# A change to a kernel

A Trainium2 kernel in Tile. Each change is traced through the code before it is run; then its result is given, and at the end why.

## The inputs

From the reference program:

~~~python
D_MODEL = 1024
BATCH = 1
SEQ = 1024
DEPTH = 1
DEC_BATCH = 1
DEC_SEQ = 32
PAST_LEN = 1024
CHUNK = 64
D_MIX = D_MODEL
D_CONV = D_MIX // 2
CONV_WIDTH = 31
CONV_BUF = CONV_WIDTH - 1
D_HGRN = D_MIX - D_CONV
HGRN_HEADS = 4
HGRN_DK = D_HGRN // HGRN_HEADS
HGRN_DV = D_HGRN // HGRN_HEADS
D_IN = 2 * D_CONV + 4 * D_HGRN
SPLITS = (D_CONV, 2 * D_CONV, 2 * D_CONV + D_HGRN, 2 * D_CONV + 2 * D_HGRN, 2 * D_CONV + 3 * D_HGRN)
N_MEM = 256
MEM_HEADS = 4
MEM_HEAD_DIM = D_MODEL // MEM_HEADS
D_FF = 2816
EPS = 1e-6
kernel_name = 'hymba_conformer_hgrn2_streaming_step'
_first_inputs = setup_inputs
~~~

The reference program's inputs, by name, type and shape:

~~~text
x_prompt: float32 [1, 1024, 1024]
x_sample: float32 [1, 32, 1024]
mem_prompt: float32 [1, 256, 1024]
state_conv: float32 [1, 1, 30, 512]
state_hgrn: float32 [1, 1, 4, 128, 128]
cache_mem_k: float32 [1, 1, 256, 4, 256]
cache_mem_v: float32 [1, 1, 256, 4, 256]
ffn1_norm: float32 [1, 1024]
ffn1_w_gate: float32 [1, 1024, 2816]
ffn1_w_up: float32 [1, 1024, 2816]
ffn1_w_down: float32 [1, 2816, 1024]
mix_norm: float32 [1, 1024]
w_in: float32 [1, 1024, 3072]
conv_dw: float32 [1, 31, 512]
conv_dw_b: float32 [1, 512]
conv_ln_g: float32 [1, 512]
conv_ln_b: float32 [1, 512]
hgrn_lb: float32 [2, 512]
hgrn_norm: float32 [1, 4, 128]
w_out: float32 [1, 1024, 1024]
mem_norm: float32 [1, 1024]
mem_wk: float32 [1, 1024, 1024]
mem_wv: float32 [1, 1024, 1024]
xattn_norm: float32 [1, 1024]
xattn_wq: float32 [1, 1024, 1024]
xattn_wo: float32 [1, 1024, 1024]
ffn2_norm: float32 [1, 1024]
ffn2_w_gate: float32 [1, 1024, 2816]
ffn2_w_up: float32 [1, 1024, 2816]
ffn2_w_down: float32 [1, 2816, 1024]
final_norm: float32 [1024]
~~~

## The kernel

This version passes the check below. Parts that the changes do not touch are left out, as marked.

~~~python
from contextlib import ExitStack
import concourse.bass as bass
import concourse.tile as tile
from concourse import mybir
from concourse.masks import make_identity
from concourse._compat import with_exitstack
F32 = mybir.dt.float32
F32R = mybir.dt.float32r
I32 = mybir.dt.int32
AF = mybir.ActivationFunctionType
ALU = mybir.AluOpType
AX = mybir.AxisListType
# ... lines 13 to 16 left out
KT = D // P
# ... lines 18 to 21 left out
NF = DFF // P
TH = 528
QB = TH // 2
KH = KT // 2
# ... lines 26 to 32 left out
NCT = DC // P
# ... lines 34 to 36 left out
BLK = ((0, 384), (384, 384), (768, 288))
# ... lines 38 to 45 left out
WARM = 12
BACK = 4
GATE = 1
AHEAD = 4
NJ = NF // 2
NM2 = KT // 2
# ... lines 52 to 57 stand in the diff
ORDERED = {mybir.EngineType.DVE, mybir.EngineType.PE}
@with_exitstack
def trunk(ctx: ExitStack, tc: tile.TileContext, a: dict, o: list):
    nc = tc.nc
    act, dve, pool, pe = nc.scalar, nc.vector, nc.gpsimd, nc.tensor
    (y_p, y_s, ncv_p, nhg_p, nmk, nmv, ncv_s, nhg_s) = o
    const = ctx.enter_context(tc.tile_pool(name="const", bufs=1))
    wpool = ctx.enter_context(tc.tile_pool(name="wpool", bufs=3))
    psum = {}
    dram = ctx.enter_context(tc.tile_pool(name="dram", bufs=1, space=DRAM))
# ... lines 68 to 92 left out
        for nm, n in part:
# ... lines 94 to 104 left out
    def other_vectors(sp):
# ... lines 106 to 121 left out
        dve.tensor_tensor(dd[:, 0, :], l0, mx, ALU.subtract)
        dve.tensor_tensor(dd[:, 1, :], l1, mx, ALU.subtract)
# ... lines 124 to 127 left out
        dve.tensor_scalar(noml, lb, 1.0, None, ALU.subtract)
# ... lines 129 to 134 left out
    def unit(src, d1):
        units.append((src, d1))
# ... lines 137 to 139 left out
    fast = set()
    def fetch():
        j = state["dma"]
        src, d1 = units[j]
# ... lines 144 to 153 left out
    def splits(n):
        return state["split"] < min(n, len(units)) and state["split"] not in fast
# ... lines 156 to 162 left out
    def w_now(i):
        while state["split"] <= i:
            split()
        return wsplit.pop(i)
    def split():
# ... lines 168 to 171 left out
        src, d1 = units[j]
        w = src.shape[1] * src.shape[2]
        hi = wpool.tile([P, 1024], F32R, tag="whi", name=f"whi{j}")[:, :w]
        lo = wpool.tile([P, 1024], F32R, tag="wlo", name=f"wlo{j}")[:, :w]
        act.activation(hi, t[:, :w], AF.Copy)
        dve.tensor_tensor(lo, t[:, :w], f32(hi), ALU.subtract)
        wsplit[j] = (hi.rearrange("p (a b) -> p a b", a=d1), lo.rearrange("p (a b) -> p a b", a=d1))
        state["split"] += 1
    def mm3(outs, lh, ll, rh, rl, start, stop):
        n = len(outs)
        for b in range(n):
            pe.matmul(outs[b], lh, rh[b], start=start, stop=False)
            pe.matmul(outs[b], lh, rl[b], start=False, stop=False)
        for b in range(n):
            pe.matmul(outs[b], ll, rh[b], start=False, stop=stop)
    side = []
    def bg(gen, rate=1.0, start=False):
        job = [gen, rate, 0.0]
        if start:
            next(gen)
        side.append(job)
        return job
    def tick():
        for job in list(side):
            job[2] += job[1]
            while job[2] >= 1.0:
                job[2] -= 1.0
                try:
                    next(job[0])
                except StopIteration:
                    side.remove(job)
                    break
    def drain(job):
        if job in side:
            for _ in job[0]:
                pass
            side.remove(job)
# ... lines 209 to 211 left out
    def chain_after(job, gen):
        while job in side:
            yield
        yield from gen
    def proj_steps(w, mcol, rhs, ks, name, by_block=False):
        hi, lo = w
        pt = [bank(f"{name}_{b}") for b in range(3)]
        outs = [pt[b][:, :BLK[b][1]] for b in range(3)]
        def steps():
            for bs in ((0,), (1,), (2,)) if by_block else ((0, 1, 2),):
                for i, (kw, kx) in enumerate(ks):
                    rr = [rhs(kx, b) for b in bs]
                    mm3([outs[b] for b in bs], hi[:, kw, mcol:mcol + P], lo[:, kw, mcol:mcol + P],
                        [x[0] for x in rr], [x[1] for x in rr], i == 0, i == len(ks) - 1)
                    yield
        return outs, steps()
# ... lines 228 to 242 left out
    def split_to(hi, lo, src, g=None):
        if g is None:
            act.activation(hi, src, AF.Copy)
            dve.tensor_tensor(lo, src, f32(hi), ALU.subtract)
        else:
            act.activation(hi, src, AF.Copy, scale=g)
            dve.scalar_tensor_tensor(lo, src, g, f32(hi), ALU.mult, ALU.subtract)
    def split_x(x, m, nm, sl=slice(0, T)):
# ... lines 251 to 266 left out
    def col_sums(src, width, pc, c0=0):
# ... lines 268 to 276 left out
    def diags(cs, c0, w):
        out, at_ = [], c0
        for c, o in cs:
# ... lines 280 to 284 left out
            out.append((dg[:, skip:skip + n], at_ - c0, n))
# ... lines 286 to 303 left out
    DORDER = ("a11", "s1", "s2", "s3", "a22", "s4", "a12")
    DSRC = {"a11": ((0, 0),), "s1": ((0, 1), (0, 0)), "s2": ((1, 1),), "s3": ((1, 1), (0, 1)), "a22": ((1, 0),),
            "s4": ((1, 1),), "a12": ((1, 0),)}
    def kp(w, c0, n):
        return w[0].rearrange("(k p) n -> p k n", p=P)[:, :, c0:c0 + n]
    def ffn_units(pre):
        up = []
# ... lines 311 to 317 stand in the diff
        for nm in DORDER:
            for u in range(NU):
                ids = []
                for r, c in DSRC[nm]:
                    parts, i, end = [], u * KT, min((u + 1) * KT, NJ * NM2)
                    while i < end:
                        mp, j = divmod(i, NJ)
                        n = min(end - i, NJ - j)
                        parts.append((i - u * KT, wd[r][:, j:j + n, (c * NM2 + mp) * P:(c * NM2 + mp + 1) * P]))
                        i += n
                    ids.append(unit(parts, end - u * KT))
                down[nm, u] = ids
                fast.update(ids)
        return up, down
    plan1 = ffn_units("ffn1")
    u_mem = {}
    for nm in ("mem_wk", "mem_wv"):
# ... lines 335 to 356 left out
    ORDER = ("a11", "s2", "s3", "a12", "s1", "a22", "s4")
    ORDER1 = ("a11", "a22", "a12", "s1", "s2", "s3", "s4")
    hd = dram.tile([len(DORDER), NJ, P, TH], F32, name="hd")
# ... lines 360 to 366 left out
    class Left:
        OWN = ("a11", "a12", "a22")
        LENT = {"s2": (0, 0), "s3": (KH, 0), "s1": (0, 1), "s4": (KH, 1)}
        def __init__(self, lp):
            self.lp, self.made, self.whole = lp, {}, set()
            self.slots = [(nm, k) for nm in ("a11", "s2", "s3", "s1", "a12", "s4")
                          for k in range(2 if nm == "a12" else KH)]
        def at(self, nm, k):
            if (nm, k) not in self.made:
                if nm in self.OWN:
                    t = own(self.lp, self.OWN.index(nm) * KH + k, [P, 2, TH], F32R, nm)
# ... lines 378 to 382 left out
        def put(self, nm, k, src):
# ... lines 384 to 386 left out
            dve.tensor_tensor(t[:, 1], src, f32(t[:, 0]), ALU.subtract)
            if k == KH - 1:
                self.whole.add(nm)
    class Blocks:
        def __init__(self, up, tp):
            self.gen, self.tp, self.made = self.make(up), tp, []
        def block(self, src):
            n = len(self.made)
            if n % 2 == 0:
                self.hi = wpool.tile([P, 1024], F32R, tag="whi", name="vhi")
                self.lo = wpool.tile([P, 1024], F32R, tag="wlo", name="vlo")
            sl = slice(n % 2 * 512, n % 2 * 512 + 512)
            hi, lo = self.hi[:, sl], self.lo[:, sl]
            act.activation(hi, src, AF.Copy)
            dve.tensor_tensor(lo, src, f32(hi), ALU.subtract)
            self.made.append((hi.rearrange("p (k n) -> p k n", k=KH), lo.rearrange("p (k n) -> p k n", k=KH)))
        def make(self, up):
            for i, (ja, jb) in enumerate(up):
                while state["dma"] < min(jb + 3, len(units)):
                    fetch()
                ra, rb = wraw.pop(ja), wraw.pop(jb)
                state["split"] = jb + 1
                b = {"a11": ra[:, :512], "a12": ra[:, 512:], "s4": rb[:, 512:]}
                b12, b22 = rb[:, :512], rb[:, 512:]
                def diff(nm, x, y):
                    b[nm] = self.tp.tile([P, 512], F32, tag="wt", name=f"b_{nm}", bufs=3)
                    dve.tensor_tensor(b[nm], x, y, ALU.subtract)
                for nm in ORDER if i else ORDER1:
                    if nm in ("s2", "a22") and "s1" not in b:
                        diff("s1", b12, b["a11"])
                        diff("s2", b22, b["s1"])
                    if nm == "a22":
                        diff("a22", b["s2"], b["a12"])
                    if nm == "s3":
                        diff("s3", b22, b12)
                    self.block(b[nm])
                    yield
        def ready(self, n):
            while len(self.made) < n and next(self.gen, 0) is None:
                pass
    class Hidden:
        def __init__(self, left, rp):
            self.left, self.rp, self.raw, self.nl, self.ns = left, rp, {}, 0, 0
            self.n = len(DORDER) * NJ
        def load(self, n):
            while self.nl < min(n, self.n, self.ns + HRAW):
                t = self.raw[self.nl] = self.rp.tile([P, TH], F32, tag="hraw", name="hraw", bufs=HRAW)
                nc.sync.dma_start(out=t, in_=hd[self.nl // NJ, self.nl % NJ])
                self.nl += 1
        def place(self, n):
            return self.left.at(*self.left.slots[n % (2 * NJ)])
        def split(self, n):
            while self.ns < min(n, self.n):
                self.load(self.ns + HRAW)
                t, s = self.raw.pop(self.ns), self.place(self.ns)
                self.ns += 1
                split_to(s[:, 0], s[:, 1], t)
            self.load(self.ns + HRAW)
    class DownBlocks:
        def __init__(self, down, lp):
            self.gen, self.lp, self.made = self.make(down), lp, []
        def make(self, down):
            keep = {}
            for nm in DORDER:
                for u in range(NU):
# ... lines 452 to 458 left out
                    if nm == "s1":
                        keep[u] = own(self.lp, 6 + u, [P, 2 * TH], F32, "keep")[:, :n * P]
                        dve.tensor_tensor(keep[u], raw[0], raw[1], ALU.subtract)
                        src = keep[u]
                    elif nm == "s2":
                        dve.tensor_tensor(keep[u], raw[0], keep[u], ALU.subtract)
                        src = keep[u]
                    elif nm == "s3":
                        dve.tensor_tensor(src, raw[0], raw[1], ALU.subtract)
                    elif nm == "a22":
                        dve.tensor_tensor(keep[u], keep[u], raw[0], ALU.subtract)
                        src = keep[u]
                    hi = wpool.tile([P, 1024], F32R, tag="whi", name="vhi")[:, :n * P]
                    lo = wpool.tile([P, 1024], F32R, tag="wlo", name="vlo")[:, :n * P]
                    act.activation(hi, src, AF.Copy)
                    dve.tensor_tensor(lo, src, f32(hi), ALU.subtract)
                    self.made.append((hi.rearrange("p (k n) -> p k n", k=n), lo.rearrange("p (k n) -> p k n", k=n)))
                    yield
        def ready(self, n):
            while len(self.made) < n and next(self.gen, 0) is None:
                pass
# ... lines 480 to 496 stand in the diff
                pe.matmul(outs[u], hi[:, k, :], A[:, 1, k, q], start=False, stop=False)
            for u in range(2):
# ... lines 499 to 510 stand in the diff
            for o, (tu, ru) in zip(outs, parts):
                if side:
# ... lines 513 to 524 stand in the diff
            def comb(nm, x, y, op, t=None):
                h[nm] = t if t is not None else self.tile(1)
                dve.tensor_tensor(h[nm], h[x], h[y], op)
                self.send(nm, j, h[nm])
            for b, nm in (((0, 0), "a11"), ((0, 1), "a12"), ((1, 1), "a22")):
                if key == b:
                    self.send(nm, j, h[key])
            if "s1" not in h and all(b in h for b in ((0, 0), (1, 0), (1, 1))):
                comb("s1", (1, 0), (1, 1), ALU.add)
                comb("s3", (0, 0), (1, 0), ALU.subtract, h[1, 0])
                comb("s2", "s1", (0, 0), ALU.subtract)
            if "s2" in h and (0, 1) in h:
                comb("s4", (0, 1), "s2", ALU.subtract)
                del self.h[j]
        def product(self, v, nm, pt, start=True):
            blocks = self.blocks
            blocks.ready(v + 1 + AHEAD)
            hi, lo = blocks.made[v]
            blocks.made[v] = None
            for k in range(KH):
                l = self.left.at(nm, k)
                kw = {"skip_group_check": True} if not start else {}
                for u in range(2):
                    o, q = pt[:, u, :QB], slice(u * QB, (u + 1) * QB)
                    pe.matmul(o, hi[:, k, :], l[:, 0, q], start=start and k == 0, stop=False, **kw)
                    pe.matmul(o, hi[:, k, :], l[:, 1, q], start=False, stop=False, **kw)
                for u in range(2):
                    o, q = pt[:, u, :QB], slice(u * QB, (u + 1) * QB)
                    pe.matmul(o, lo[:, k, :], l[:, 0, q], start=False, stop=k == KH - 1, **kw)
# ... lines 554 to 562 stand in the diff
                    if side == 0:
                        self.g[key] = t = t if t is not None else self.tile()
                        act.activation(t, src, AF.Silu)
                    else:
                        dve.tensor_tensor(self.g[key], self.g[key], src, ALU.mult)
# ... lines 568 to 573 stand in the diff
                        dve.tensor_tensor(c, t["u3"], B["s1"], ALU.add)
                        done((1, 1), c)
                    if "a22" in B and (1, 0) not in t and (1, 1) in t:
                        c = t[1, 0] = t["u3"]
                        dve.tensor_tensor(c, c, B["a22"], ALU.subtract)
                        done((1, 0), c)
                for nm in order:
# ... lines 581 to 594 stand in the diff
                        B[nm] = pt[:, :, :QB]
                        self.product(v, nm, pt)
                        if nm == "a11":
                            B1 = pt
                            t["p1"] = self.tile(side)
                            act.activation(t["p1"], B[nm], AF.Copy)
                        elif nm == "s2":
                            dve.tensor_tensor(t["p1"], t["p1"], B[nm], ALU.add)
                        elif nm == "s3":
                            t["u3"] = self.tile(side)
                            dve.tensor_tensor(t["u3"], t["p1"], B[nm], ALU.add)
                            rest()
                        elif nm == "a22" and order is ORDER1:
                            c = self.tile(side)
                            act.activation(c, B[nm], AF.Copy)
                            B[nm] = c
                        else:
                            B0 = pt if nm == "s1" else B0
# ... lines 613 to 618 stand in the diff
            xs = x[:, k, half(hf)]
            dve.scalar_tensor_tensor(xs, xs, gcol(gain, k), r_t[:, half(hf)], ALU.mult, ALU.mult)
        def puts(*todo):
            last = None
            for nm, k, src in todo:
                g = left.put(nm, k, src)
# ... lines 625 to 631 left out
        def add(dst, p_, q, op):
            dve.tensor_tensor(dst, p_, q, op)
# ... lines 634 to 636 left out
        yield from puts(*[("a11", k, x[:, k, h0]) for k in range(KH)])
        while "own" not in free:
            yield
        yield from puts(*[("a12", k, x[:, KH + k, h0]) for k in range(KH)])
        for k in range(KT):
            norm_x(k, 1)
            yield
        yield from puts(*[("a22", k, x[:, KH + k, h1]) for k in range(KH)])
# ... lines 645 to 650 stand in the diff
            yield
            add(x[:, KH + k, h0], x[:, KH + k, h0], x[:, k, h0], ALU.subtract)
            yield
        todo = [("s1", KH, h1, 1), ("s2", 0, h0, 0), ("s3", 0, h1, 0), ("s4", KH, h0, 1)]
        while todo:
            job = next((j for j in todo if j[3] in free), None)
# ... lines 657 to 663 stand in the diff
    def down_phase(hid, blocks, x, up_, last):
        U = [up_.tile([P, 2, QB], F32, name=f"u{mp}") for mp in range(NM2)]
        def load_x(m, hf):
            nc.sync.dma_start(out=x[:, m, half(hf)], in_=xd[m, :, half(hf)])
        def add(m, hf, p_, by=0.5):
            xs = pair(x[:, m, half(hf)])
            dve.scalar_tensor_tensor(xs, p_, by, xs, ALU.mult, ALU.add)
        def take(nm, mp, p_):
            u, m, n = U[mp], mp, mp + NM2
            if nm == "a11":
                act.activation(u, p_, AF.Copy)
                add(m, 0, p_)
            elif nm == "s1":
                add(n, 1, p_)
                add(n, 0, p_)
            elif nm == "s2":
                dve.tensor_tensor(u, u, p_, ALU.add)
                add(n, 0, u)
            elif nm == "s3":
                dve.tensor_tensor(u, u, p_, ALU.add)
                add(m, 1, u)
                add(n, 1, u)
                last(n, 1)
            elif nm == "a22":
                add(m, 1, p_, -0.5)
                last(m, 1)
            elif nm == "s4":
                add(n, 0, p_)
                last(n, 0)
            else:
                add(m, 0, p_)
                last(m, 0)
        loads = {"a11": lambda mp: ((mp, 0), (mp + NM2, 1)), "s1": lambda mp: ((mp + NM2, 0),),
                 "s2": lambda mp: ((mp, 1),)}
        for pi, nm in enumerate(DORDER):
            for mp in range(NM2):
                pt = two("pdn")
                for k in range(NJ):
                    i = mp * NJ + k
                    if i % KT == 0:
                        blocks.ready(pi * NU + i // KT + 3)
                        hi, lo = blocks.made[pi * NU + i // KT]
                    if pi == 0 and mp == 0:
                        hid.split(k + 1 + HLOOK)
                    hid.split((pi + 1) * NJ + (i + 1) // NM2)
                    l = hid.place(pi * NJ + k)
# ... lines 710 to 712 left out
                    wh, wl = hi[:, i % KT, :], lo[:, i % KT, :]
                    for u in range(2):
                        o, q = pt[:, u, :QB], slice(u * QB, (u + 1) * QB)
                        pe.matmul(o, wh, l[:, 0, q], start=k == 0, stop=False)
                        pe.matmul(o, wh, l[:, 1, q], start=False, stop=False)
                    for u in range(2):
                        o, q = pt[:, u, :QB], slice(u * QB, (u + 1) * QB)
                        pe.matmul(o, wl, l[:, 0, q], start=False, stop=k == NJ - 1)
                    tick()
                take(nm, mp, pt[:, :, :QB])
# ... lines 723 to 729 left out
    xs0 = ExitStack()
    x0p = xs0.enter_context(tc.tile_pool(name="x0p", bufs=1, side="right", reuse_waits="tile"))
    x = x0p.tile([P, KT, T], F32, name="x0")
    lps = ExitStack()
    lp = lps.enter_context(tc.tile_pool(name="left1", bufs=1))
    left = Left(lp)
    tps = ExitStack()
    tp = tps.enter_context(tc.tile_pool(name="t1", bufs=1, reuse_waits="tile"))
    up1, down1 = plan1
    hps = ExitStack()
    hrs = ExitStack()
    H = {}
    def late_pool(xs, j, left):
        xs.close()
        hr = hrs.enter_context(tc.tile_pool(name=f"hraw{j}", bufs=1, side="right", reuse_waits="tile"))
        H["hid"] = Hidden(left, hr)
        return hps.enter_context(tc.tile_pool(name=f"late{j}", bufs=1, side="right", reuse_waits="tile"))
    def down_ahead(n, down):
        if n <= 6:
            H["hid"].split(H["hid"].ns + 2)
# ... lines 750 to 755 stand in the diff
        ss = const.tile([P, NR], F32, name="ss")
        rv = const.tile([P, 2, NR], F32, name="rv")
        g1 = tp.tile([rows[0][1], P], F32, name="g1")
        rowt = [own(lp, j, [P, 2 * TH], F32, "row")[:RT, :D] for j in range(NR)]
        def load_rows(*tts):
            for tt in tts:
# ... lines 762 to 767 left out
        def square(tt):
            junk = tp.tile([P, 512], F32, tag="wt", name="junk", bufs=3)
# ... lines 770 to 778 left out
        def root_rows(hf):
            for u in range(2):
# ... lines 781 to 786 left out
                act.activation(r_t[:, hf * TH + u * QB:hf * TH + (u + 1) * QB], pr[:, :QB], AF.Copy)
        def turn(hf, k):
# ... lines 789 to 794 left out
            sls = [slice(hf * TH + u * QB, hf * TH + (u + 1) * QB) for u in range(2)]
            for u in range(2):
                act.activation(A[:, 0, k, sls[u]], px[u][:, :QB], AF.Copy, scale=g)
            dve.tensor_copy(x[:, k, sls[0]], px[0][:, :QB])
            act.activation(x[:, k, sls[1]], px[1][:, :QB], AF.Copy)
            for u in range(2):
                dve.scalar_tensor_tensor(A[:, 1, k, sls[u]], px[u][:, :QB], g, f32(A[:, 0, k, sls[u]]),
                                         ALU.mult, ALU.subtract)
            nc.sync.dma_start(out=xd[k, :, half(hf)], in_=x[:, k, half(hf)])
        pw = bank("warm")
        for _ in range(WARM):
            pe.transpose(pw[:, :P], ident, ident)
        vec_rows(g1, 0, rows[:1])
        load_rows(*range(HR))
        fetch()
        fetch()
# ... lines 811 to 817 stand in the diff
        turn(*seq[0])
        for s in range(2):
            U.weight(0, s)
        for i, (hf, k) in enumerate(seq):
            if i + 1 < len(seq):
                turn(*seq[i + 1])
            else:
                free.add("own")
# ... lines 826 to 829 left out
            if i == KT + 2:
                U.weight(1, 0)
            for s in range(2):
                U.step([G[s][:, u, :QB] for u in range(2)], 0, s, hf, k)
            if k < HR:
                square(hf * HR + k)
            if k == KT - 1:
                root_rows(hf)
                for s in range(2):
# ... lines 839 to 849 stand in the diff
            return t
        U.fast(left, blocks, job, more, lambda n: down_ahead(n, down1))
    tps.close()
    hps.close()
    xs1 = ExitStack()
    x1p = xs1.enter_context(tc.tile_pool(name="x1p", bufs=1, side="right", reuse_waits="tile"))
    x = x1p.tile([P, KT, T], F32, name="x")
    memp = xs1.enter_context(tc.tile_pool(name="memp", bufs=1, side="right", reuse_waits="tile"))
    mT = []
    def mem_prep():
        mT.extend(own(lp, 6 + j, [P, 2, 2, NM], F32R, "mT") for j in range(4))
        for mt in range(2):
            t = own(lp, 10 + mt, [P, 2 * TH], F32, "mem")[:, :D]
            ms = memp.tile([P, 6], F32, tag="ms", name="ms", bufs=2)
            nc.sync.dma_start(out=t, in_=a["mem_prompt"][0, mt * P:(mt + 1) * P, :])
            yield
            for hf in range(2):
                act.activation(bank("pmq"), t[:, hf * 512:(hf + 1) * 512], AF.Square, accum_out=ms[:, hf:hf + 1])
            dve.tensor_tensor(ms[:, 2:3], ms[:, 0:1], ms[:, 1:2], ALU.add)
            dve.tensor_scalar(ms[:, 3:4], ms[:, 2:3], 1.0 / D, EPS, ALU.mult, ALU.add)
            rsqrt(ms[:, 4:5], ms[:, 3:4], ms[:, 5:6])
            dve.tensor_scalar(t, t, ms[:, 4:5], None, ALU.mult)
            yield
            for hf in range(2):
                pt = bank("pmt")
                for kk in range(4):
                    pe.transpose(pt[:, kk * P:(kk + 1) * P], t[:, (hf * 4 + kk) * P:(hf * 4 + kk + 1) * P], ident)
                for kk in range(4):
                    k = hf * 4 + kk
                    split_to(mT[k // 2][:, 0, k % 2, mt * P:(mt + 1) * P], mT[k // 2][:, 1, k % 2, mt * P:(mt + 1) * P],
                             pt[:, kk * P:(kk + 1) * P], gcol("mem_norm", k))
                yield
    sums = [0, 0]
    def last1(m, hf):
        sum_sq(memp, x, m, sl=half(hf), w=TH, first=not sums[hf])
# ... lines 885 to 891 stand in the diff
    drain(jm[0])
    fps.close()
    kvd = dram.tile([2, 2, P, D], F32, name="kvd")
    def normed():
        for _ in range(2):
            yield
# ... lines 898 to 905 left out
    with tc.tile_pool(name="kvst", bufs=1, reuse_waits="tile") as kp_:
        jn = bg(normed())
        for ni, (nm, dst) in enumerate((("mem_wk", nmk), ("mem_wv", nmv))):
            for c in range(2):
# ... lines 910 to 920 left out
                for mt in range(2):
                    kv = kp_.tile([P, 512], F32, tag="kv", name="kv", bufs=2)
                    act.activation(kv, pk[mt], AF.Copy)
                    nc.sync.dma_start(out=dst[0, 0].rearrange("m h d -> m (h d)")[mt * P:(mt + 1) * P, c * 512:(c + 1) * 512],
                                   in_=kv)
                    nc.sync.dma_start(out=kvd[ni, mt, :, c * 512:(c + 1) * 512], in_=kv)
        drain(jn)
# ... lines 928 to 934 left out
    with tc.tile_pool(name="heads", bufs=1, reuse_waits="tile") as hp, tc.manual_schedule(engines=ORDERED):
# ... lines 936 to 957 left out
        def taps():
            left = {ct: 0 for ct in range(NCT)}
            turn_ = 0
            while left:
                ready = [ct for ct in left if glu_done[ct]][:2]
                if not ready:
# ... lines 964 to 966 left out
                ct = ready[turn_ % len(ready)]
                k = left[ct]
# ... lines 969 to 974 left out
                left[ct] += 1
                if left[ct] == CW:
                    del left[ct]
# ... lines 978 to 983 left out
        def layer_norm():
            YB = YX // 3
            plan, cur = {}, {}
            def sums(b, sl):
                s1, s2 = tmp("l1", 2)[:, :YB], tmp("l2", 2)[:, :YB]
                cur[b] = (s1, s2)
                dve.tensor_tensor(s1, ycv[:, 0, sl], ycv[:, 1, sl], ALU.add)
                dve.tensor_tensor(s2, ycv[:, 2, sl], ycv[:, 3, sl], ALU.add)
                dve.tensor_tensor(s1, s1, s2, ALU.add)
# ... lines 993 to 995 left out
            def centre(b, sl, cts):
                s1, s2 = cur[b]
                for ct in cts:
                    dve.scalar_tensor_tensor(ycv[:, ct, sl], cur["pm"], -1.0 / DC, ycv[:, ct, sl], ALU.mult, ALU.add)
                    act.activation(s2 if ct else s1, ycv[:, ct, sl], AF.Square)
            def squares(b):
                s1, s2 = cur[b]
                dve.tensor_tensor(s1, s1, s2, ALU.add)
# ... lines 1004 to 1016 left out
            for b in range(3):
# ... lines 1018 to 1024 left out
                ):
                    plan.setdefault(LN_STEP * b + dt_, []).append(f)
                end = 2 * LN_STEP + 9
                plan.setdefault(end + b, []).append(lambda b=b: diag(b))
                plan.setdefault(end + 2 + b, []).append(lambda b=b: rows_(b))
                plan.setdefault(end + 3 + b, []).append(lambda b=b, sl=sl: scale(b, sl))
            plan.setdefault(end - 1, []).append(root)
# ... lines 1032 to 1049 left out
        jtaps = bg(chain(taps(), layer_norm(), swish()), RATE_CONV)
# ... lines 1051 to 1069 left out
        def new_conv():
            for nm, c0, dst in (("p", CB + NP - CB, ncv_p), ("s", UX - CB, ncv_s)):
# ... lines 1072 to 1076 left out
                nc.sync.dma_start(out=dst[0, 0], in_=nb)
                yield
        drain(bg(new_conv()))
# ... lines 1080 to 1127 left out
        def stage_a(h):
# ... lines 1129 to 1142 left out
            for b in range(3):
                pairs = PAIRS[b]
                nfull = sum(1 for _, n in pairs if n == P)
                for nm, src in (("tv", st["i"][b]), ("tk", st["kd"][b])):
# ... lines 1147 to 1153 left out
                    st[nm].append(t)
                yield
        def stage_b(h):
# ... lines 1157 to 1160 left out
            def later(t, f):
                todo.setdefault(t, []).append(f)
            def chain_step(b, j, o0, n, chs, cur):
# ... lines 1164 to 1171 left out
                for ci, (q0, qn) in enumerate(chs):
                    states.append(cur["S"])
# ... lines 1174 to 1177 left out
                    if cur["W"] is None:
# ... lines 1179 to 1185 left out
            def outs(b, j, o0, n, chs, cur):
# ... lines 1187 to 1212 left out
                dve.scalar_tensor_tensor(uy[:, h, c0:c0 + w], cur["py", b][:, :w], gcol("hgrn_norm", h), st["g"][b],
                                         ALU.mult, ALU.mult)
# ... lines 1215 to 1217 left out
            for b in range(3):
                for j, (o0, n) in enumerate(PAIRS[b]):
                    chs = [(0, NS)] if n < P else [(0, 64), (64, 64)]
                    later(p + LAG, lambda b=b, j=j, o0=o0, n=n, chs=chs: outs(b, j, o0, n, chs, cur))
# ... lines 1222 to 1231 left out
        for h in range(NH):
            st = ST[h] = {}
            if h:
                jb = bg(stage_b(h - 1))
            pt = proj(w_of(u_head[h]["f"]), 0, a_rhs, ALLK, "phf")
            jf = bg(evac_f(h, pt, st), start=True)
            pt = proj(w_of(u_head[h]["q"]), 0, a_rhs, ALLK, "phq")
            drain(jf)
            jq = bg(evac("q", pt, st), start=True)
            pt = proj(w_of(u_head[h]["i"]), 0, a_rhs, ALLK, "phi")
            drain(jq)
            if jb is not None:
                drain(jb)
            drain(bg(evac("i", pt, st)))
            ja = bg(stage_a(h))
            if h < NH - 1:
                pt = proj(w_of(u_head[h]["g"]), 0, a_rhs, ALLK, "phg")
                drain(ja)
                drain(bg(evac("g", pt, st)))
        drain(jtaps)
        ja[1] = 2.0
        jy = bg(fill_a())
        jb = bg(chain_after(ja, stage_b(NH - 1)), RATE_LAST)
        pt = proj(w_of(u_head[NH - 1]["g"]), 0, a_rhs, ALLK, "phg")
        drain(ja)
        drain(jy)
        drain(bg(evac("g", pt, st)))
# ... lines 1259 to 1262 left out
        drain(jb)
        drain(bg(last_out()))
        finish(po0)
    xs2 = ExitStack()
    x2p = xs2.enter_context(tc.tile_pool(name="x2p", bufs=1, side="right", reuse_waits="tile"))
# ... lines 1268 to 1270 left out
    with tc.tile_pool(name="outp", bufs=1, reuse_waits="tile") as op:
# ... lines 1272 to 1281 left out
        for m in range(KT):
            ja = bg(refill()) if m == KT - 1 else None
            pt = proj(w_of(u_out[m]), 0, a_rhs, ALLK, "pwo") if m else po0[0]
            drain(ja)
# ... lines 1286 to 1290 left out
        jr = bg(sums())
        pq0 = proj(w_of(u_q[0][0]), 0, a_rhs, ALLK, "pq")
        drain(jr)
    mixo.close()
    with tc.tile_pool(name="attn", bufs=1, reuse_waits="tile") as ap:
# ... lines 1296 to 1316 left out
        def prep_kv(h, nm, kr, vr):
# ... lines 1318 to 1325 left out
            dve.tensor_tensor(kT[:, 1], pk3, f32(kT[:, 0]), ALU.subtract)
# ... lines 1327 to 1331 left out
        def scores(h):
# ... lines 1333 to 1339 left out
            for tt in range(9):
# ... lines 1341 to 1352 left out
                dve.tensor_reduce(mx[:, 0:1], pscore, AX.X, ALU.max)
# ... lines 1354 to 1359 left out
        def mix_values(h):
            vT, vs, pr = KV[h]["p"][1], KV[h]["s"][1], PR[h]
            of = OF[h] = ap.tile([P, 2, 2, T], F32R, tag="q" if h == NH - 1 else "of", name="of", bufs=1)
            for b in range(3):
# ... lines 1364 to 1366 left out
                for mt in range(2):
# ... lines 1368 to 1371 left out
                    dve.tensor_tensor(pT[:, 1, mt, :np_], pt[:, :np_], f32(pT[:, 0, mt, :np_]), ALU.subtract)
# ... lines 1373 to 1379 left out
                for dt_ in range(2):
# ... lines 1381 to 1392 left out
                    dve.tensor_tensor(of[:, 1, dt_, cols(b)], po[:, :w], f32(of[:, 0, dt_, cols(b)]), ALU.subtract)
                yield
        def do_wo(h, last=None):
# ... lines 1396 to 1398 left out
            for j in range(2):
                w = w_of(u_wo[h][j])
                for jm in range(4):
                    m = j * 4 + jm
                    pt = proj(w, jm * P, o_rhs, [(0, 0), (1, 1)], "pwa")
                    for b in range(3):
                        dve.tensor_tensor(x[:, m, cols(b)], pt[b], x[:, m, cols(b)], ALU.add)
                    if last is not None:
                        last(m)
        do_q(0)
        for h in range(NH):
            js = bg(chain(scores(h), mix_values(h)), RS0 if h == 0 else RS)
# ... lines 1411 to 1414 left out
            drain(js)
        def last_wo(m):
            nc.sync.dma_start(out=xd[m], in_=x[:, m, :])
            split_x(x, m, "ffn2_norm")
            if m == KH:
                G[0] = [bank("cg")[:, :QB] for _ in range(2)]
            while m >= KH and len(ahead) < m:
                U.step(G[0], 0, 0, 0, len(ahead))
                ahead.append(m)
# ... lines 1424 to 1428 left out
        up2, down2 = plan2
        U = Up(up2, None)
        G, ahead = {}, []
        of = OF[NH - 1]
        for j in range(2):
            wh, wl = w_of(u_wo[NH - 1][j])
            for jm in range(4):
                m = j * 4 + jm
                ws = slice(jm * P, (jm + 1) * P)
                for hf in range(2):
                    pt = two("pwa")
                    for k in range(2):
                        qs = [slice(hf * TH + u * QB, hf * TH + (u + 1) * QB) for u in range(2)]
                        for u in range(2):
                            pe.matmul(pt[:, u, :QB], wh[:, k, ws], of[:, 0, k, qs[u]], start=k == 0, stop=False)
                            pe.matmul(pt[:, u, :QB], wh[:, k, ws], of[:, 1, k, qs[u]], start=False, stop=False)
                        for u in range(2):
                            pe.matmul(pt[:, u, :QB], wl[:, k, ws], of[:, 0, k, qs[u]], start=False, stop=k == 1)
                    xs = pair(x[:, m, half(hf)])
                    dve.tensor_tensor(xs, pt[:, :, :QB], xs, ALU.add)
                last_wo(m)
    lps = ExitStack()
    lp = lps.enter_context(tc.tile_pool(name="left2", bufs=1, reuse_waits="tile"))
    left = Left(lp)
    tps = ExitStack()
    tp = U.tp = tps.enter_context(tc.tile_pool(name="t2", bufs=1, reuse_waits="tile"))
# ... lines 1455 to 1461 stand in the diff
                sq = [tp.tile([P, 2, QB], F32, tag="t", name="sq", bufs=7) for _ in range(2)]
                for hf in range(2):
                    act.activation(sq[hf], pair(x[:, m, half(hf)]), AF.Square)
                    rs = pair(r_t[:, half(hf)])
                    dve.tensor_tensor(rs, rs, sq[hf], ALU.add)
                yield
            yield
            pc = pcr[:, 0, QB:]
# ... lines 1470 to 1473 left out
            for c0 in range(0, T, QB):
                u = c0 // QB % 2
                for dg, o, n in diags(cs, c0, QB):
                    pe.matmul(pcr[:, u, o:o + n], ones, dg, start=True, stop=True)
                act.activation(r_t[:, c0:c0 + QB], pcr[:, u, :QB], AF.Copy)
                yield
        while len(ahead) < KT:
            U.step(G[0], 0, 0, 0, len(ahead))
            ahead.append(KT)
        G[1], G[2] = two("cg"), two("cg")
        jr = bg(norm2(two("pcr")))
        for gi, (s, hf) in ((1, (1, 0)), (2, (0, 1))):
            for k in range(KT):
                U.step([G[gi][:, u, :QB] for u in range(2)], 0, s, hf, k)
        drain(jr)
        U.take(0, 0, 0, G[0])
        U.take(0, 1, 0, [G[1][:, :, :QB]])
        U.take(0, 0, 1, [G[2][:, :, :QB]])
# ... lines 1492 to 1502 stand in the diff
    xs1 = ExitStack()
    x3p = xs1.enter_context(tc.tile_pool(name="x3p", bufs=1, side="right", reuse_waits="tile"))
    x = x3p.tile([P, KT, T], F32, name="x3")
    Y, sums = {}, [0, 0]
    def y_tile(tt):
        if tt not in Y:
            Y[tt] = own(lp, 6 + tt if tt < 5 else 11, [P, 2 * TH], F32, "y")[:, :D]
        return Y[tt]
    def last2(m, hf):
# ... lines 1512 to 1514 left out
        if hf == 1 and sums[1] == KT:
            bg(first_tokens(), 0.2)
        if hf == 0 and m % 2:
            end = sums[0] == KT
            job = bg(last_tokens(m - 1, end), 1.0)
            if end:
                drain(job)
# ... lines 1522 to 1573 left out
    with tc.manual_schedule(engines=START):
        down_phase(H["hid"], H["down"], x, x3p, last2)
# ... lines 1576 to 1586 left out
def kernel(**inputs):
# ... lines 1588 to 1591 left out
    arrays, args, outs = {}, {}, []
    for name in _INS:
        v = _np.ascontiguousarray(inputs[name])
        arrays[f"in_{name}"] = v
        args[name] = nc.dram_tensor(f"in_{name}", v.shape, mybir.dt.from_np(v.dtype), kind="ExternalInput").ap()
    for i, shape in enumerate(_OUTS):
        outs.append(nc.dram_tensor(f"out_{i}", shape, F32, kind="ExternalOutput").ap())
    with tile.TileContext(nc) as tc:
        trunk(tc, args, outs)
    r = _run(nc, [arrays], core_ids=[0])
    return tuple(r.results[0][f"out_{i}"] for i in range(len(_OUTS)))
~~~

## The check

Each version is built for the chip and then run in the instruction-level simulator with its race detector on. The run must end, and the outputs must be finite and agree with the reference within bounds. A version can fail by a data race, a semaphore race, a deadlock, NaN or inf, wrong values, a read of memory that it has not written, or a refusal by the build. The simulator fills memory that was never written with NaN and refuses most reads of bytes that still belong to an earlier tile. Tile gives a tile its slot at its first write; tiles of one tag take their slots in the order in which the code first writes them, while other ready work may be reordered; a deadlock over slots is found when the kernel is built. The race detector takes semaphore waits and drains, with what follows from them, as order. Queue order serves between TensorE's matmuls and transposes, except in the row-tile case below; on another engine it does not order a compute instruction's write after an earlier compute instruction's read, whatever the distance. It also counts as data races, when nothing orders them, two engines on one PSUM bank and 32-partition quadrant, reads included; two matmuls from different row tiles of one tiling mode into one bank and quadrant; and two Pool instructions in which different Q7 cores both read or both write the same 16 partitions, the cores being counted from each operand's start partition. A wait on an engine's compute instruction covers its earlier compute instructions. Most reads of SBUF or PSUM bytes last written under another tensor's name are refused, padding included.

## Change 1, to the kernel above

~~~diff
--- before.py
+++ after.py
@@ -52,6 +52,7 @@
 NU = -(-NJ * NM2 // KT)
 HRAW = 4
 HLOOK = 3
+PLAIN = 3
 BEHIND = 2
 ROOT = 4
 START = {mybir.EngineType.DVE, mybir.EngineType.PE, mybir.EngineType.Activation}
@@ -311,7 +312,7 @@
         for f in range(0, NF, 2):
             for nm in ("_w_gate", "_w_up"):
                 up.append(tuple(unit(kp(a[pre + nm], (f + i) * P, P), KT) for i in range(2)))
-                if f:
+                if len(up) > PLAIN:
                     fast.update(up[-1])
         wd = a[pre + "_w_down"][0].rearrange("(j r p) n -> r p j n", r=2, p=P)
         down = {}
@@ -480,17 +481,17 @@
     class Up:
         def __init__(self, up, tp):
             self.up, self.tp, self.late, self.g = up, tp, None, {}
-            self.w, self.h = {}, {}
+            self.w, self.h, self.pend = {}, {}, []
         def tile(self, side=0):
             if side and self.late:
                 return self.late.tile([P, 2, QB], F32, tag="t", name="t", bufs=12)
             return self.tp.tile([P, 2, QB], F32, tag="t", name="t", bufs=7)
-        def weight(self, side, i):
-            if (side, i) not in self.w:
-                self.w[side, i] = w_now(self.up[side][i])
-            return self.w[side, i]
-        def step(self, outs, side, i, hf, k):
-            hi, lo = self.weight(side, i)
+        def weight(self, p, i):
+            if (p, i) not in self.w:
+                self.w[p, i] = w_now(self.up[p][i])
+            return self.w[p, i]
+        def step(self, outs, p, i, hf, k):
+            hi, lo = self.weight(p, i)
             for u in range(2):
                 q = slice(hf * TH + u * QB, hf * TH + (u + 1) * QB)
                 pe.matmul(outs[u], hi[:, k, :], A[:, 0, k, q], start=k == 0, stop=False)
@@ -499,12 +500,13 @@
                 q = slice(hf * TH + u * QB, hf * TH + (u + 1) * QB)
                 pe.matmul(outs[u], lo[:, k, :], A[:, 0, k, q], start=False, stop=k == KT - 1)
             tick()
-        def plain(self, side, i, hf):
+        def plain(self, p, i, hf):
             X = two("cx")
             for k in range(KT):
-                self.step([X[:, u, :QB] for u in range(2)], side, i, hf, k)
-            self.take(side, i, hf, [X[:, :, :QB]])
-        def take(self, side, i, hf, outs):
+                self.step([X[:, u, :QB] for u in range(2)], p, i, hf, k)
+            self.take(p, i, hf, [X[:, :, :QB]])
+        def take(self, p, i, hf, outs):
+            side = p % 2
             r = pair(r_t[:, half(hf)])
             t = self.g[hf, i] if side else self.tile()
             parts = [(t, r)] if len(outs) == 1 else [(t[:, u], r[:, u]) for u in range(2)]
@@ -513,12 +515,17 @@
                     dve.tensor_tensor(tu, tu, ru, ALU.mult)
                 dve.tensor_tensor(tu, o, tu if side else ru, ALU.mult)
             if side:
-                self.whole(0, (hf, i))
+                self.whole(p // 2, (hf, i))
+                self.flush()
             else:
                 act.activation(t, t, AF.Silu)
                 self.g[hf, i] = t
         def send(self, nm, j, t):
-            nc.sync.dma_start(out=hd[DORDER.index(nm), j], in_=t.rearrange("p u q -> p (u q)"))
+            self.pend.append((hd[DORDER.index(nm), j], t.rearrange("p u q -> p (u q)")))
+        def flush(self):
+            for dst, src in self.pend:
+                nc.sync.dma_start(out=dst, in_=src)
+            self.pend.clear()
         def whole(self, j, key):
             g, h = self.g, self.h.setdefault(j, {})
             h[key] = g.pop(key)
@@ -554,9 +561,9 @@
                 tick()
         def fast(self, left, blocks, before, more, after):
             self.left, self.blocks = left, blocks
-            v, n = 0, 7 * len(self.up[2:])
-            for p in range(2, len(self.up)):
-                side, f, order = p % 2, p - p % 2, ORDER1 if p == 2 else ORDER
+            v, n = 0, 7 * len(self.up[PLAIN:])
+            for p in range(PLAIN, len(self.up)):
+                side, f, order = p % 2, p - p % 2, ORDER1 if p == PLAIN else ORDER
                 B, t = {}, {}
                 def done(key, t, pt=None):
                     src = pt if pt is not None else t
@@ -568,6 +575,13 @@
                         self.whole(f // 2, key)
                 def rest():
                     if "u3" not in t:
+                        return
+                    if order is ORDER1:
+                        c = B["a22"]
+                        dve.tensor_tensor(c, t["u3"], c, ALU.subtract)
+                        done((1, 0), c)
+                        dve.tensor_tensor(t["u3"], t["u3"], B["s1"], ALU.add)
+                        done((1, 1), t["u3"])
                         return
                     if "s1" in B and (1, 1) not in t:
                         c = t[1, 1] = self.tile(side)
@@ -581,14 +595,14 @@
                     while nm not in left.whole:
                         next(before[0], None)
                     if nm == "s4":
-                        drain(before)
+                        if p == PLAIN:
+                            drain(before)
+                            self.late = more()
                         self.product(v, nm, B0, False)
                         dve.tensor_tensor(t["p1"], t["p1"], B["s1"], ALU.add)
                         done((0, 1), t["p1"])
                     elif nm == "a12":
                         self.product(v, nm, B1, False)
-                        if p == 3:
-                            self.late = more()
                         done((0, 0), None, B["a11"])
                     else:
                         pt = two(f"p{nm}")
@@ -613,6 +627,7 @@
                             rest()
                     v += 1
                     after(n - v)
+                    self.flush()
     def build(left, x, gain, free, blocks):
         h0, h1 = half(0), half(1)
         def norm_x(k, hf):
@@ -645,6 +660,7 @@
         for k in range(KH):
             add(x[:, KH + k, h1], x[:, KH + k, h1], x[:, k, h1], ALU.add)
             yield
+        for k in range(KH):
             add(x[:, k, h1], x[:, k, h0], x[:, k, h1], ALU.subtract)
             yield
             add(x[:, k, h0], x[:, KH + k, h1], x[:, k, h0], ALU.subtract)
@@ -657,7 +673,6 @@
             if job is None:
                 yield
                 continue
-            blocks.ready(2)
             todo.remove(job)
             nm, k0, h, _ = job
             yield from puts(*[(nm, k, x[:, k0 + k, h]) for k in range(KH)])
@@ -750,6 +765,19 @@
         if n == 1:
             H["down"] = DownBlocks(down, lp)
             H["down"].ready(2)
+    def rest_plain():
+        U.weight(1, 1)
+        U.weight(2, 0)
+        for hf in range(2):
+            for s in range(2):
+                if hf == s == 1:
+                    U.weight(2, 1)
+                U.plain(1, s, hf)
+        blocks.ready(2)
+        for hf in range(2):
+            for s in range(2):
+                U.plain(2, s, hf)
+            free.add(hf)
     with tc.manual_schedule(engines=START):
         NR = T // RT
         HR = NR // 2
@@ -811,7 +839,7 @@
         load_rows(*range(HR, NR))
         vec_cols(g1, 0, rows[0][1])
         U = Up(up1, tp)
-        blocks = Blocks(up1[2:], tp)
+        blocks = Blocks(up1[PLAIN:], tp)
         free = set()
         jb = build(left, x, "ffn1_norm", free, blocks)
         seq = [(hf, k) for hf in range(2) for k in range(KT)]
@@ -839,11 +867,7 @@
                     U.take(0, s, hf, [G[s][:, :, :QB]])
                 if hf == 0:
                     job = bg(jb)
-        U.weight(1, 1)
-        for hf in range(2):
-            for s in range(2):
-                U.plain(1, s, hf)
-            free.add(hf)
+        rest_plain()
         def more():
             t = late_pool(xs0, 1, left)
             bg(other_vectors(t), 0.1)
@@ -885,7 +909,7 @@
         sums[hf] += 1
         nc.sync.dma_start(out=xd[m, :, half(hf)], in_=x[:, m, half(hf)])
         if sums == [1, KT]:
-            jm.append(bg(mem_prep(), 0.1))
+            jm.append(bg(mem_prep(), 0.2))
     jm = []
     with tc.manual_schedule(engines=START):
         down_phase(H["hid"], H["down"], x, memp, last1)
@@ -1455,7 +1479,7 @@
     hps = ExitStack()
     hrs = ExitStack()
     with tc.manual_schedule(engines=START):
-        blocks = Blocks(up2[2:], tp)
+        blocks = Blocks(up2[PLAIN:], tp)
         free = {"own"}
         def norm2(pcr):
             for m in range(KT - BEHIND, KT):
@@ -1492,11 +1516,7 @@
         job = bg(build(left, x, "ffn2_norm", free, blocks))
         U.weight(1, 0)
         U.plain(0, 1, 1)
-        U.weight(1, 1)
-        for hf in range(2):
-            for s in range(2):
-                U.plain(1, s, hf)
-            free.add(hf)
+        rest_plain()
         U.fast(left, blocks, job, lambda: late_pool(xs2, 2, left), lambda n: down_ahead(n, down2))
     tps.close()
     hps.close()
~~~

### Trace

1. Hunks in order.
 - `PLAIN = 3` is new, and `if len(up) > PLAIN` decides which units go into `fast`.
 - `Up` gains `pend`; `weight`, `step`, `plain` and `take` are indexed by p, with `side = p % 2`.
 - `send` now appends to `pend`. `flush` issues the DMAs into the DRAM tile `hd`. `take` flushes after `whole`.
 - `fast` starts at p = 3. ORDER1 is used at p = 3, and `rest` has an ORDER1 branch.
 - `drain(before)` and `more()` both move to s4 of p = PLAIN. `self.flush()` follows `after(n - v)`.
 - `build` splits one loop in two and loses `blocks.ready(2)`.
 - `rest_plain` is new (tags whi/wlo, PSUM "cx"). `Blocks` gets `up[PLAIN:]` twice. The `mem_prep` rate becomes 0.2.

2. Which units are fast? NF = 2816/128 = 22, so `up` has 22 entries, alternately gate (even p) and up (odd p). The test runs after the append, so `len(up)` is 4 for up[3]. That is the first fast pair, and up[0..2] remain plain. This agrees with `Blocks(up1[PLAIN:], tp)`: units 6,7 come first and the state goes to `jb + 1` = 8.

3. Are the weight slots (bufs=3 of whi and wlo) enough in `rest_plain`? (1,0) is already split; `U.weight(1, 1)` and `U.weight(2, 0)` make three. The fourth, (2,1), is requested at hf = s = 1, after the last `plain(1, 0, 1)` has read (1,0), so it can take that slot. `blocks.ready(2)` comes after `plain(1, 1, 1)`, the last reader of (1,1), and two half-width blocks share one hi and one lo tile. No wait on a later PE instruction arises. The raw weight buffers are in left-out lines and are not judged.

4. Do the seven "t" slots of `tp` suffice without `late`? At p = 1 there are four g tiles, then s1, s2 and s4 from `comb`: seven. `take` flushes their DMAs, which depend only on producers.
 Plain p = 2 makes four g tiles. At p = 3, p1 is the fifth, the a22 copy the sixth, u3 the seventh. `rest` at s3 finishes with c after `done((1, 0), c)` and with u3 after `done((1, 1), t["u3"])`. Only then does `whole(1, (1,1))` call `comb`, which wants two new tiles, s1 and s2. Those two slots have been released. s4 runs after `self.late = more()` and takes its tile from late. Space works without a cycle.

5. Is the ORDER1 algebra right? Keys are (token half, feature half). (1,0) becomes u3 − a22 in c, an SBUF copy. (1,1) then becomes u3 + s1, in place, with `B["s1"]` in PSUM as the only PSUM tensor input of that DVE instruction. That matches the old branch, which did the same sums in another order. (0,1) at s4 adds p1 to the bank in which s4 accumulated over s1; `rest` has read s1 alone by then, since s3 precedes s4, and the tile dependency holds the matmul behind that read.

6. Does moving `more()` close x0 too early? `late_pool` does `xs.close()`, and `drain(before)` stands directly above it, so every read of x by `build` has been issued. For p > 3 nothing of `before` remains, so skipping the drain loses nothing. In `build`, s1's sums are now all formed before `x[:, k, h1]` is overwritten; each k touches its own columns, so the values are unchanged.

7. Deferred sends: can a read of `hd` be traced before its write? The only reader is `Hidden.load`, `in_=hd[self.nl // NJ, self.nl % NJ]`, reached through `after` → `down_ahead`, `if n <= 6: H["hid"].split(H["hid"].ns + 2)`. In `fast` the order is `v += 1`, `after(n - v)`, `self.flush()`. So whatever the current product sent is still in `pend` while `after` runs.
 Here n = 7·19 = 133. The last p is 21, with f = 20 and j = 10, and v goes from 126 to 132 through ORDER = a11, s2, s3, a12, s1, a22, s4.
 - a11 (n−v = 6): split(2). ns ends at 2, and loads reach nl = ns + HRAW = 6.
 - s2 (5): ns = 4, nl = 8.
 - s3 (4): ns = 6, nl = 10, that is indices 0..9, hd["a11"] for j = 0..9. These were sent at earlier p and flushed.
 - a12 (3): the product calls `done((0, 0), None, B["a11"])`, then `whole(10, (0,0))`, whose line `if key == b: self.send(nm, j, h[key])` appends (hd[a11, 10], tile) to `pend`. Then `after(3)` runs split(8): with ns = 6 the load is a no-op, ns becomes 7, and `self.load(self.ns + HRAW)` loads index 10.
 Index 10 is `hd[10 // 11, 10 % 11]` = hd[0, 10], exactly the entry whose write waits in `pend`. The write DMA is created one line later.

8. Could the hardware or Tile still run the write first? Tile follows accesses as traced: the load of hd[0,10] precedes any write to it, so no read-after-write edge exists. The later store becomes a write after that read and is made to wait for it. Reordering cannot rescue the read. The sync engine's queue would not either: there too the store waits for the load.
 In the kernel before the change, `send` issued the DMA inside `whole`, before `after(3)`, so the edge existed.

9. What does the read meet? In ffn1, `hd` is one dram tile whose entries are written once per FFN, by `send`, as far as the printed lines show. hd[0,10] has never been written, so its bytes are the simulator's NaN fill. If the simulator lets the copy through, `split_to(s[:, 0], s[:, 1], t)` would then carry it into the left operand for k = 10 of the a11 down products, and into every output. In ffn2 the same load would find ffn1's old value.

10. Remaining reads of `hd`. At s1 (2) loads reach nl = 14, at a22 (1) 16, at s4 (0) 18: indices 12..17 are s1 entries j = 1..6, sent in earlier p and flushed. The s1 entry for j = 10 is index 21 and is loaded in `down_phase`, after the final flush. Only index 10 is hit. The doubled `mem_prep` rate ends in `drain(jm[0])` and adds no access.

11. Weighing. Slots, weights, algebra and pool closing hold on the printed lines. Step 7's fault does not depend on the schedule: one hidden row is fetched from DRAM before its store is issued. The forecast is a failure by reading memory never written, with NaN as the visible form if the simulator lets the copy through.

Verdict before the run: it reads memory that it has not written, or goes out of bounds (chance of passing: 4 in 100).

### Result

The version produced NaN or inf.

~~~text
NonfiniteError: hd_81 has 67584 nan elements, 100%
~~~

## Trying a fix

Step 7 found it. The message's 67584 NaN elements are 128·528, one whole `hd` entry, which fits hd[0,10]; `hd_81` is the DRAM tile. The repair must issue pending stores before `after` traces loads. `take` already flushes before any such load, so no other printed place needs mending.

~~~diff
--- before.py
+++ after.py
@@ -627,6 +627,6 @@
                             rest()
                     v += 1
+                    self.flush()
                     after(n - v)
-                    self.flush()
     def build(left, x, gain, free, blocks):
         h0, h1 = half(0), half(1)
~~~

With the flush first, the store of hd[0,10] made by a12 at p = 21 is traced before `after(3)` loads it, so Tile records the read after the write in both FFNs. Sends stay deferred to the end of each product, and no tile or slot is added. The remaining risk is a fault hidden by the NaN: the new ORDER1 sums, the later `more()` or left-out lines. Their printed arithmetic and slot counts hold. Chance of passing: 90 in 100.

The patched version passed the check.

The pass confirms that storing before `after(n - v)` removes the NaN. The patch cures the fault: Tile now sees hd[0, 10] written before it is read. The sends stay deferred to each product's end. Given up is only that, for n − v ≤ 6, `down_ahead`'s loads are traced ahead of that product's stores. The pass proves no other hunk alone, and the patched version was not run on a chip.

## Why change 1 failed

Tile draws a dependency from the accesses in the order in which the code traces them, so a load traced before its store gets no edge that could hold it back. That rule comes from Tile and decides the case; the message shows only its result. Before the change, `send` called `dma_start` itself inside `whole`, ahead of the callback.

A chip would be harmed too: the load reads stale DRAM, and in ffn2 it reads ffn1's value (not run).

The trace in hindsight. Step 7 decided it, and its counts hold. `after(3)` also loads index 11, hd["s1"] for j = 0, which an earlier flush had stored. Step 9's NaN fill is confirmed by the run.

Step 9 is false in one phrase, "into every output": `mem_prep` starts from `mem_prompt`, and the outputs nmk and nmv are made from those memory rows through mem_wk and mem_wv, not from `hd`, so the NaN would not reach them. The lines that form `pk` are left out, so this rests on the printed ones around them.

The message names the tile and the size of one entry, but not its index; that the entry is hd[0, 10] rests on step 7's count. The patched version leaves the lines of steps 3 to 6 unchanged, so its pass agrees with their slot counts, algebra and pool closing. Step 3 left the raw weight buffers open because their lines are left out; the pass settles that.

To carry over. When a change defers stores into a list, run with numbers each iteration in which a reader can load, here the last, and check that every load traced before the flush reads only entries whose current store is already traced; an older value left in the entry is not enough. Here the reader was hidden in a callback called just before the flush.
